# A change to a kernel

A Trainium2 kernel in Tile. Each change is traced through the code before it is run; then its result is given, and at the end why.

## The inputs

From the reference program:

~~~python
D_MODEL = 1024
BATCH = 1
SEQ = 512
DEPTH = 2
HEAD_DIM = 64
A_HEADS = 4
DILATED_PATTERNS = ((128, 1), (512, 4), (2048, 16))
WIN_BLOCK = 64
B_HEADS = 8
MLA_Q_LORA = 384
MLA_KV_LORA = 256
MLA_NOPE = 64
MLA_ROPE = 32
MLA_V = 64
ROPE_THETA = 10000.0
C_HEADS = 4
DIFF_QK = 32
DIFF_V = 64
D_FF = 2816
QUERY_BLOCK = 128
EPS = 1e-6
NEG_INF = -1e30
A_COLS = 3 * A_HEADS * HEAD_DIM
B_COLS = MLA_Q_LORA + MLA_KV_LORA + MLA_ROPE
C_COLS = 2 * (C_HEADS * 2 * DIFF_QK) + C_HEADS * DIFF_V
N_IN = A_COLS + B_COLS + C_COLS
D_MIX = A_HEADS * HEAD_DIM + B_HEADS * MLA_V + C_HEADS * DIFF_V
kernel_name = "hybrid_dilated_mla_diff_macaron_encoder"
_drawn_inputs = setup_inputs
def setup_inputs(seed: int = 0) -> dict:
    key = jax.random.key(seed)
    ks = iter(jax.random.split(key, 32))
    f32 = jnp.float32
    def dense(shape, fan_in):
        return jax.random.normal(next(ks), shape, f32) * (fan_in ** -0.5)
    def gain(shape):
        return 1.0 + 0.02 * jax.random.normal(next(ks), shape, f32)
    return {
        "x": jax.random.normal(next(ks), (BATCH, SEQ, D_MODEL), f32),
        "positions": jnp.broadcast_to(jnp.arange(SEQ, dtype=jnp.int32), (BATCH, SEQ)),
        "ffn1_norm": gain((DEPTH, D_MODEL)),
        "ffn1_w_gate": dense((DEPTH, D_MODEL, D_FF), D_MODEL),
        "ffn1_w_up": dense((DEPTH, D_MODEL, D_FF), D_MODEL),
        "ffn1_w_down": dense((DEPTH, D_FF, D_MODEL), D_FF),
        "mix_norm": gain((DEPTH, D_MODEL)),
        "w_in": dense((DEPTH, D_MODEL, N_IN), D_MODEL),
        "mla_q_norm": gain((DEPTH, MLA_Q_LORA)),
        "mla_w_uq": dense((DEPTH, MLA_Q_LORA, B_HEADS * (MLA_NOPE + MLA_ROPE)), MLA_Q_LORA),
        "mla_kv_norm": gain((DEPTH, MLA_KV_LORA)),
        "mla_w_ukv": dense((DEPTH, MLA_KV_LORA, B_HEADS * (MLA_NOPE + MLA_V)), MLA_KV_LORA),
        "diff_lambda_q1": 0.1 * jax.random.normal(next(ks), (DEPTH, DIFF_QK), f32),
        "diff_lambda_k1": 0.1 * jax.random.normal(next(ks), (DEPTH, DIFF_QK), f32),
        "diff_lambda_q2": 0.1 * jax.random.normal(next(ks), (DEPTH, DIFF_QK), f32),
        "diff_lambda_k2": 0.1 * jax.random.normal(next(ks), (DEPTH, DIFF_QK), f32),
        "diff_head_norm": gain((DEPTH, DIFF_V)),
        "w_out": dense((DEPTH, D_MIX, D_MODEL), D_MIX),
        "ffn2_norm": gain((DEPTH, D_MODEL)),
        "ffn2_w_gate": dense((DEPTH, D_MODEL, D_FF), D_MODEL),
        "ffn2_w_up": dense((DEPTH, D_MODEL, D_FF), D_MODEL),
        "ffn2_w_down": dense((DEPTH, D_FF, D_MODEL), D_FF),
        "final_norm": gain((D_MODEL,)),
    }
def setup_inputs(seed=0):
    import zlib
    import numpy as np
    out = dict(_drawn_inputs(seed))
    spreads = {}
    factors = {'ffn1_norm': 4.17,
     'mix_norm': 2.944,
     'mla_q_norm': 8.0,
     'mla_kv_norm': 8.0,
     'diff_lambda_k2': 4.032,
     'diff_head_norm': 5.375,
     'ffn2_norm': 5.408,
     'final_norm': 2.741}
    for name, (base, spread) in spreads.items():
        noise = np.random.default_rng([zlib.crc32(name.encode()), seed]).standard_normal(out[name].shape)
        drawn = base * np.exp(spread * noise) if base else spread * noise
        out[name] = __import__('jax').numpy.asarray(drawn.astype(out[name].dtype))
    for name, factor in factors.items():
        out[name] = (out[name] * factor).astype(out[name].dtype)
    return out
~~~

## The kernel

This version passes the check below.

~~~python
import math
from contextlib import ExitStack
from functools import partial
import numpy as np
import concourse.bass as bass
import concourse.tile as tile
from concourse import mybir
F32 = mybir.dt.float32
F32R = mybir.dt.float32r
I32 = mybir.dt.int32
AF = mybir.ActivationFunctionType
ALU = mybir.AluOpType
AX = mybir.AxisListType
P = 128
D = 1024
S = 512
DEPTH = 2
DFF = 2816
KD = D // P
QC = S // P
NJ = DFF // P
HJ = NJ // 2
EPS = 1e-6
A_SLOPE = [2.0 ** -(2 * i + 1) for i in range(4)]
C_SLOPE = [2.0 ** -(2 * i + 2) for i in range(4)]
BIG = 3.0e38
G_F1, G_MIX, G_F2, G_FIN, G_Q, G_KV, G_DH = 0, 16, 32, 48, 56, 62, 66
NG = 68
C_ID, C_BONES, C_ONES, C_INV, C_SGN, C_CSC, C_ASC = 0, 128, 256, 384, 385, 386, 388
NCONST = 390
def slowly(steps, n):
    for _ in steps:
        for _ in range(n):
            yield
def finish(steps):
    while True:
        try:
            next(steps)
        except StopIteration as e:
            return e.value
class Kern:
    def __init__(self, ctx, tc, io, out):
        self.tc = tc
        self.nc = tc.nc
        self.io = io
        self.out = out
        pool = lambda name, bufs, **kw: ctx.enter_context(tc.tile_pool(name=name, bufs=bufs, **kw))
        self.keep = pool("keep", 1)
        self.slots = pool("slots", 52)
        self.big = pool("big", 7)
        self.wraw = pool("wraw", 3)
        self.whi = pool("whi", 3)
        self.wlo = pool("wlo", 3)
        self.small = pool("small", 12)
        self.dram = pool("dram", 1, space=bass.MemoryType.DRAM)
        self.psum = pool("psum", 8, space=bass.MemoryType.PSUM)
        self.n = 0
        self.nd, self.ba = [], [[] for _ in range(4)]
        self.running = []
    def name(self, s):
        self.n += 1
        return f"{s}_{self.n}"
    def slot(self, s, dt=F32, parts=P):
        return self.slots.tile([parts, S], dt, tag="s", name=self.name(s))
    def pair(self, s):
        return self.slot(s + "h", F32R), self.slot(s + "l", F32R)
    def bigt(self, s, shape, dt=F32):
        return self.big.tile(shape, dt, tag="b", name=self.name(s))
    def ps(self, s):
        return self.psum.tile([P, S], F32, tag="ps", name=self.name(s))
    def col(self, s, n=1):
        return self.small.tile([P, n], F32, tag=f"c{n}", name=self.name(s))
    def start(self, steps):
        self.running.append(steps)
    def tick(self):
        for g in list(self.running):
            if next(g, 1):
                self.running.remove(g)
    def ticking(self, steps):
        for _ in steps:
            self.tick()
    def settle(self):
        while self.running:
            self.tick()
    def stream(self, blocks):
        self.blocks = blocks
        self.loaded = {}
        self.halves = {}
        self.nload = self.nsplit = self.nget = 0
        self.advance()
    def advance(self, ahead=1):
        nc = self.nc
        while self.nload < len(self.blocks) and self.nload < self.nget + 3:
            src = self.blocks[self.nload]
            t = self.wraw.tile(list(src.shape), F32, tag="w", name=self.name("wr"))
            nc.sync.dma_start(t, src)
            self.loaded[self.nload] = t
            self.nload += 1
        while self.nsplit < self.nload and self.nsplit < self.nget + 1 + ahead:
            t = self.loaded.pop(self.nsplit)
            hi = self.whi.tile(list(t.shape), F32R, tag="w", name=self.name("wh"))
            lo = self.wlo.tile(list(t.shape), F32R, tag="w", name=self.name("wl"))
            nc.scalar.copy(hi, t)
            nc.vector.tensor_tensor(lo, t, hi.bitcast(F32), ALU.subtract)
            self.halves[self.nsplit] = (hi, lo)
            self.nsplit += 1
    def weight(self, ahead=1):
        self.advance(ahead)
        w = self.halves.pop(self.nget)
        self.nget += 1
        return w
    def mm3(self, ps, a, b, first, last):
        mm = self.nc.tensor.matmul
        mm(ps, a[0], b[0], start=first, stop=False)
        mm(ps, a[0], b[1], start=False, stop=False)
        mm(ps, a[1], b[0], start=False, stop=last)
    class Norm:
        pass
    def norm_chunk(self, nm, src, gain, last):
        nc = self.nc
        if gain is not None:
            hi, lo = self.pair("xg")
            nc.scalar.activation(hi, src, AF.Copy, scale=gain)
        sq = self.slot("sq")
        nc.scalar.activation(sq, src, AF.Square)
        yield
        if gain is not None:
            nc.vector.scalar_tensor_tensor(lo, src, gain, hi.bitcast(F32), ALU.mult, ALU.subtract)
            nm.xg.append((hi, lo))
        if nm.acc is None:
            nm.acc = sq
        else:
            nc.gpsimd.tensor_tensor(nm.acc, nm.acc, sq, ALU.add)
        if last:
            yield
            if gain is None or nm.scale:
                nc.scalar.preload_act_table_set("natural_log_exp_and_others")
            r = yield from self.rstd_steps(nm.acc, self.ones, nm.dim)
            if nm.scale:
                nm.rs = self.slot("rs")
                nc.vector.tensor_scalar(nm.rs, r, nm.scale, None, ALU.mult)
            nm.r = r
    def new_norm(self, dim=D, scale=None):
        nm = Kern.Norm()
        nm.xg, nm.acc, nm.r, nm.rc, nm.dim, nm.scale = [], None, None, None, dim, scale
        return nm
    def rstd_steps(self, acc, ones, dim):
        nc = self.nc
        hi, lo = self.pair("ss")
        nc.scalar.copy(hi, acc)
        yield
        nc.vector.tensor_tensor(lo, acc, hi.bitcast(F32), ALU.subtract)
        yield
        ps = self.ps("ssq")
        nc.tensor.matmul(ps, ones, hi, start=True, stop=False)
        nc.tensor.matmul(ps, ones, lo, start=False, stop=True)
        yield
        v = self.slot("var")
        nc.vector.tensor_scalar(v, ps, 1.0 / dim, EPS, ALU.mult, ALU.add)
        yield
        y = self.slot("y")
        nc.scalar.activation(y, v, AF.Ln)
        nc.scalar.activation(y, y, AF.Exp, scale=-0.5)
        yield
        t = self.slot("nt")
        nc.vector.tensor_tensor(t, y, y, ALU.mult)
        nc.vector.tensor_tensor(t, t, v, ALU.mult)
        nc.vector.tensor_scalar(t, t, -0.5, 1.5, ALU.mult, ALU.add)
        r = self.slot("r")
        nc.vector.tensor_tensor(r, t, y, ALU.mult)
        return r
    def rstd(self, acc, ones, dim):
        return finish(self.rstd_steps(acc, ones, dim))
    def split_steps(self, src, s, scale=None, eng=None):
        hi, lo = self.pair(s)
        nc = self.nc
        if scale is None:
            nc.scalar.copy(hi, src)
            yield
            (eng or nc.vector).tensor_tensor(lo, src, hi.bitcast(F32), ALU.subtract)
        else:
            nc.scalar.activation(hi, src, AF.Copy, scale=scale)
            yield
            nc.vector.scalar_tensor_tensor(lo, src, scale, hi.bitcast(F32), ALU.mult, ALU.subtract)
        return hi, lo
    def rcol_steps(self, nm):
        nc = self.nc
        while nm.r is None:
            yield
        ps = self.ps("rc")
        for t in range(QC):
            nc.tensor.transpose(ps[:, t * P:(t + 1) * P], nm.r[:, t * P:(t + 1) * P], self.ident)
        yield
        c = self.col("rcol", 4)
        nc.vector.tensor_copy(c, ps.rearrange("p (t c) -> p t c", t=QC)[:, :, 0])
        nm.rc = c
    def setup(self):
        nc, io, keep = self.nc, self.io, self.keep
        self.x = []
        self.gains = keep.tile([P, NG], F32, name="gains")
        nc.scalar.dma_start(self.gains, io["gains"])
        for k in range(KD):
            t = self.slot("x")
            nc.scalar.dma_start(t, io["xT"][:, k, :])
            self.x.append(t)
        cst = keep.tile([P, NCONST], F32, name="cst")
        nc.scalar.dma_start(cst, io["consts"])
        self.ident = cst[:, C_ID:C_ID + P]
        self.cst = cst
        rep = keep.tile([P, 256], F32R, name="rep")
        nc.vector.tensor_copy(rep, cst[:, C_BONES:C_BONES + 256])
        self.bones = rep[:, 0:P]
        self.ones = rep[:, P:2 * P]
    def setup_angles(self):
        nc, io, keep = self.nc, self.io, self.keep
        cst = self.cst
        self.posr = keep.tile([P, S], I32, name="posr")
        nc.sync.dma_start(self.posr, io["pos"].partition_broadcast(P))
        self.posc = keep.tile([P, QC], I32, name="posc")
        nc.sync.dma_start(self.posc, io["posc"])
        ang = self.slot("ang")
        nc.vector.tensor_copy(ang, self.posr)
        nc.vector.tensor_scalar(ang, ang, cst[:, C_INV:C_INV + 1], None, ALU.mult)
        kk = self.slot("kk")
        magic = 1.5 * 2.0 ** 23
        nc.vector.tensor_scalar(kk, ang, 1.0 / (2 * math.pi), magic, ALU.mult, ALU.add)
        nc.vector.tensor_scalar(kk, kk, magic, None, ALU.subtract)
        c1 = 6.28125
        c2 = float(np.float32(np.floor((2 * math.pi - c1) * 2.0 ** 21) / 2.0 ** 21))
        c3 = 2 * math.pi - c1 - c2
        for c in (c1, c2, c3):
            nc.vector.scalar_tensor_tensor(ang, kk, -c, ang, ALU.mult, ALU.add)
        lim = 3.1415925
        nc.vector.tensor_scalar(ang, ang, lim, -lim, ALU.min, ALU.max)
        self.sinT = keep.tile([P, S], F32, name="sinT")
        self.cosT = keep.tile([P, S], F32, name="cosT")
        nc.scalar.activation(self.sinT, ang, AF.Sin)
        nc.vector.tensor_scalar(self.sinT, self.sinT, cst[:, C_SGN:C_SGN + 1], None, ALU.mult)
        nc.scalar.activation(kk, ang, AF.Sin, scale=0.5)
        nc.vector.tensor_tensor(kk, kk, kk, ALU.mult)
        nc.vector.tensor_scalar(self.cosT, kk, -2.0, 1.0, ALU.mult, ALU.add)
    def setup_bias(self, q):
        nc = self.nc
        d, f, nd = self.slot("di", I32), self.slot("df"), self.slot("nd")
        nc.gpsimd.tensor_tensor(d, self.posr, self.posc[:, q:q + 1].broadcast_to([P, S]), ALU.subtract)
        yield
        nc.vector.tensor_copy(f, d)
        nc.vector.scalar_tensor_tensor(nd, f, -1.0, f, ALU.mult, ALU.min)
        yield
        t = self.dram.tile([P, S], F32, name=f"nd{q}")
        nc.gpsimd.dma_start(t, nd)
        self.nd.append(t)
        for h in range(4):
            b = self.slot("bi")
            nc.gpsimd.dma_start(b, self.io["lncm"][h, :, q, :])
            yield
            nc.gpsimd.tensor_tensor(b, b, nd, ALU.add)
            t = self.dram.tile([P, S], F32, name=f"ba{h}_{q}")
            nc.gpsimd.dma_start(t, b)
            self.ba[h].append(t)
    def setup_all(self):
        self.setup_angles()
        for q in range(QC):
            yield
            yield from self.setup_bias(q)
    def ffn_blocks(self, l, f):
        out = []
        for h in range(2):
            for j in range(HJ):
                for g in range(2):
                    out.append(self.io["wgu"][l, f, h * HJ + j, :, g])
            for m in range(KD):
                out.append(self.io["wdn"][l, f, h, m, :, 0:6])
                out.append(self.io["wdn"][l, f, h, m, :, 6:11])
        return out
    def product(self, ps, w, rhs, ks, first, last, i0=0):
        for k in ks:
            self.mm3(ps, (w[0][:, k - i0, :], w[1][:, k - i0, :]), rhs[k], k == first, k == last)
            if k % 2:
                self.tick()
    def gate_steps(self, nm, pss, hi, lo):
        nc = self.nc
        while nm.r is None:
            yield
        t = self.slot("t1")
        nc.vector.tensor_tensor(t, pss[0], nm.r, ALU.mult)
        yield
        nc.scalar.activation(t, t, AF.Silu)
        yield
        nc.vector.tensor_tensor(t, pss[1], t, ALU.mult)
        yield
        nc.scalar.copy(hi, t)
        yield
        nc.vector.tensor_tensor(lo, t, hi.bitcast(F32), ALU.subtract)
    def down_steps(self, nm, m, ps, after):
        nc = self.nc
        t = self.slot("dt")
        nc.vector.tensor_tensor(t, ps, nm.rs, ALU.mult)
        nc.vector.tensor_tensor(self.x[m], self.x[m], t, ALU.add)
        yield
        if after:
            yield from after(m)
    def ffn(self, nm, after, task=None):
        for half in range(2):
            hh = [self.bigt("hh", [P, 4, S], F32R) for _ in range(3)]
            hl = [self.bigt("hl", [P, 4, S], F32R) for _ in range(3)]
            h = [(hh[k // 4][:, k % 4, :], hl[k // 4][:, k % 4, :]) for k in range(HJ)]
            for j in range(HJ):
                if j == 1 and task and half == 0:
                    self.start(slowly(task, 6))
                w = [self.weight()]
                pss = [self.ps("gu"), self.ps("gu")]
                self.product(pss[0], w[0], nm.xg, range(KD - 1), 0, KD - 1)
                w.append(self.weight())
                self.product(pss[1], w[1], nm.xg, range(KD - 1), 0, KD - 1)
                for g in range(2):
                    self.product(pss[g], w[g], nm.xg, [KD - 1], 0, KD - 1)
                self.start(self.gate_steps(nm, pss, *h[j]))
            if half == 1:
                nm.xg = None
            for m in range(KD):
                ps = self.ps("dn")
                for c in range(2):
                    w = self.weight()
                    self.product(ps, w, h, range(6 * c, 6 + 5 * c), 0, HJ - 1, 6 * c)
                self.start(self.down_steps(nm, m, ps, after if half == 1 else None))
    def scores(self, q, k, rows, qc):
        ps = self.ps("sc")
        c = slice(qc * P, (qc + 1) * P)
        self.mm3(ps, (q[0][rows, c], q[1][rows, c]), (k[0][rows, :], k[1][rows, :]), True, True)
        return ps
    def biased_max(self, ps, bias, scale):
        p, nm = self.slot("p"), self.col("nm")
        self.nc.vector.tensor_tensor_reduce(p, ps, bias, -scale, BIG, ALU.add, ALU.min, accum_out=nm)
        return p, p, nm, -1.0
    def plain_max(self, ps):
        nm = self.col("nm")
        self.nc.vector.tensor_reduce(nm, ps, AX.X, ALU.max, negate=True)
        return None, ps, nm, 1.0
    def exp(self, e):
        p, src, nm, scale = e
        if p is None:
            p = self.slot("p")
        s = self.col("s")
        self.nc.scalar.activation(p, src, AF.Exp, bias=nm, scale=scale, accum_out=s)
        return p, s
    def new_pt(self):
        return (self.bigt("pth", [P, QC, S], F32R), self.bigt("ptl", [P, QC, S], F32R))
    def turn(self, u, pt):
        nc = self.nc
        ps = self.ps("tr")
        for k in range(QC):
            c = slice(k * P, (k + 1) * P)
            nc.tensor.transpose(ps[:, c], u["p"][:, c], self.ident)
        c = slice(u["qc"] * P, (u["qc"] + 1) * P)
        u["t"] = (pt[0][:, :, c], pt[1][:, :, c], ps.rearrange("p (k c) -> p k c", k=QC))
    def turned_hi(self, u):
        hi, lo, src = u["t"]
        self.nc.scalar.copy(hi, src)
    def turned_lo(self, u):
        hi, lo, src = u["t"]
        self.nc.vector.tensor_tensor(lo, src, hi.bitcast(F32), ALU.subtract)
    def weigh(self, v, par, pt, o, odd, light):
        nc = self.nc
        ps = self.ps("av")
        c = slice(odd * P, (odd + 1) * P)
        for k in range(QC):
            nc.tensor.matmul(ps, v[:, par, k, c], pt[0][:, k, :], start=(k == 0), stop=False)
            nc.tensor.matmul(ps, v[:, par, k, c], pt[1][:, k, :], start=False, stop=(k == QC - 1))
        yield
        mine, other = (slice(64, 128), slice(0, 64)) if odd else (slice(0, 64), slice(64, 128))
        if light:
            t = self.slot("ot")
            nc.scalar.copy(t[mine, :], ps[other, :])
            nc.scalar.copy(o[mine, :], ps[mine, :])
            yield
            nc.gpsimd.tensor_tensor(o[mine, :], t[mine, :], o[mine, :], ALU.add)
        else:
            nc.scalar.copy(o[mine, :], ps[other, :])
            yield
            nc.vector.tensor_tensor(o[mine, :], ps[mine, :], o[mine, :], ALU.add)
        yield
    def put_v(self, v, kc, ps, rc):
        nc = self.nc
        src = ps.rearrange("p (a e c) -> p a e c", e=2, c=64)
        dst = v[:, :, kc, :].rearrange("p a (f c) -> p a f c", f=4)
        hi = dst[:, :, 0:4:3, :]
        lo = dst[:, :, 1:3, :]
        nc.scalar.activation(hi, src, AF.Copy, scale=rc)
        yield
        for e in range(2):
            nc.vector.scalar_tensor_tensor(lo[:, :, e, :], src[:, :, e, :], rc, hi[:, :, e, :].bitcast(F32),
                                           ALU.mult, ALU.subtract)
    def mix_blocks(self, l):
        io = self.io
        out = [io["wf"][l, t] for t in range(9, 13)]
        out += [io["wv"][l, :, 2 * i:2 * i + 2] for i in range(4)]
        out += [io["wf"][l, t] for t in range(4, 9)]
        out += [io["wkpe"][l]]
        out += [io["wf"][l, t] for t in range(4)]
        out += [io["wuq"][l, :, 4:6], io["wkvv"][l], io["wkvn"][l], io["wuq"][l, :, 0:2], io["wuq"][l, :, 2:4]]
        out += [io["wo"][l, m] for m in range(KD)]
        return out
    def project(self, nm, act, cols=P):
        w = self.weight()
        ps = self.ps("pj")
        for k in range(KD):
            self.mm3(ps[0:cols], (w[0][:, k, :], w[1][:, k, :]), nm.xg[k], k == 0, k == KD - 1)
            if k % 2:
                yield
        self.start(self.projected(nm, ps, act, cols))
    def projected(self, nm, ps, act, n):
        while nm.r is None:
            yield
        t = self.slot("pt")
        self.nc.vector.tensor_tensor(t[0:n], ps[0:n], nm.r[0:n], ALU.mult)
        yield
        yield from act(t)
    def rope_steps(self, t, n, s):
        nc = self.nc
        sh = self.slot("rsh")
        nc.vector.stream_shuffle(sh[0:n], t[0:n], list(range(16, 32)) + list(range(16)))
        yield
        nc.gpsimd.tensor_tensor(sh[0:n], sh[0:n], self.sinT[0:n], ALU.mult)
        nc.gpsimd.tensor_tensor(t[0:n], t[0:n], self.cosT[0:n], ALU.mult)
        nc.gpsimd.tensor_tensor(t[0:n], t[0:n], sh[0:n], ALU.add)
        yield
        hi, lo = self.pair(s)
        nc.scalar.copy(hi[0:n], t[0:n])
        yield
        nc.vector.tensor_tensor(lo[0:n], t[0:n], hi[0:n].bitcast(F32), ALU.subtract)
        return hi, lo
    def lam_steps(self, l, res):
        nc = self.nc
        lam_init = 0.8 - 0.6 * math.exp(-0.3 * l)
        lv = self.slot("lv")
        nc.sync.dma_start(lv[:, 0:128], self.io["lams"][l:l + 1, :].partition_broadcast(P))
        yield
        yield
        e = self.col("le", 2)
        lam = self.col("lam", 2)
        junk = self.slot("junk")
        for i in range(2):
            nc.vector.tensor_tensor_reduce(junk[:, 0:32], lv[:, 64 * i:64 * i + 32], lv[:, 64 * i + 32:64 * i + 64],
                                           1.0, 0.0, ALU.mult, ALU.add, accum_out=e[:, i:i + 1])
        yield
        nc.scalar.activation(e, e, AF.Exp)
        yield
        nc.vector.tensor_tensor(lam[:, 0:1], e[:, 1:2], e[:, 0:1], ALU.subtract)
        nc.vector.tensor_scalar(lam[:, 0:1], lam[:, 0:1], lam_init, None, ALU.subtract)
        nc.vector.tensor_scalar(lam[:, 1:2], self.gains[:, G_DH + l:G_DH + l + 1], 1.0 - lam_init, None, ALU.mult)
        res["nlam"], res["gdh"] = lam[:, 0:1], lam[:, 1:2]
    def mix(self, l, nm, after):
        nc, io = self.nc, self.io
        g = self.gains
        bt = {}
        ab, cb = {}, {}
        def keep_split(d, key, scale=None):
            def act(t):
                d[key] = yield from self.split_steps(t, key[0], scale)
            return act
        nq, nkv = self.new_norm(384, 96 ** -0.5), self.new_norm(256)
        def keep_norm(n, base, t, last):
            return lambda x: self.norm_chunk(n, x, g[:, base + t:base + t + 1], last)
        def keep_rope(t):
            bt["krot"] = yield from self.rope_steps(t, 32, "krot")
        self.start(self.rcol_steps(nm))
        for t in range(2):
            self.ticking(self.project(nm, keep_split(cb, ("q", t), self.cst[:, C_CSC + t:C_CSC + t + 1])))
        self.start(self.lam_steps(l, bt))
        for t in range(2):
            self.ticking(self.project(nm, keep_split(cb, ("k", t))))
        va = self.bigt("va", [P, 2, QC, 256], F32R)
        vc = self.bigt("vc", [P, 2, QC, 256], F32R)
        pv = [self.ps("pv") for _ in range(QC)]
        for i in range(4):
            w = self.weight()
            for t in range(QC):
                c = slice(t * P, (t + 1) * P)
                for kk in range(2):
                    k = 2 * i + kk
                    self.mm3(pv[t], (nm.xg[k][0][:, c], nm.xg[k][1][:, c]), (w[0][:, kk, :], w[1][:, kk, :]),
                             k == 0, k == KD - 1)
                if i == 3:
                    self.start(self.put_v(va, t, pv[t][:, 0:256], nm.rc[:, t:t + 1]))
                    self.start(self.put_v(vc, t, pv[t][:, 256:512], nm.rc[:, t:t + 1]))
                self.tick()
        def fill():
            for t in range(3):
                yield from self.project(nm, keep_norm(nq, G_Q + 3 * l, t, t == 2))
            for t in range(2):
                yield from self.project(nm, keep_norm(nkv, G_KV + 2 * l, t, t == 1))
            self.start(self.rcol_steps(nkv))
            yield from self.project(nm, keep_rope, 32)
            for t in range(2):
                yield from self.project(nm, keep_split(ab, ("q", t), self.cst[:, C_ASC + t:C_ASC + t + 1]))
            for t in range(2):
                yield from self.project(nm, keep_split(ab, ("k", t)))
            nm.xg = nm.acc = None
        filler = [fill()]
        mixed = {}
        outs = {}
        def middle(u):
            rs = []
            for p, s in u["e"]:
                ri = self.col("ri")
                nc.vector.reciprocal(ri, s)
                rs.append(ri)
            p = u["p"] = u["e"][0][0]
            if len(rs) == 2:
                nc.vector.tensor_tensor(rs[1], rs[1], bt["nlam"], ALU.mult)
            for (q, s), ri in zip(u["e"], rs):
                nc.gpsimd.tensor_scalar(q, q, ri, 1.0, ALU.mult, ALU.mult)
            if len(rs) == 2:
                nc.gpsimd.tensor_tensor(p, p, u["e"][1][0], ALU.add)
        def head_a(h):
            pr, odd = divmod(h, 2)
            rows = slice(64 * odd, 64 * odd + 64)
            st = {}
            def load(u):
                u["b"] = self.slot("bias")
                nc.sync.dma_start(u["b"], self.ba[h][u["qc"]])
            def front(u):
                u["e"] = [self.biased_max(self.scores(ab["q", pr], ab["k", pr], rows, u["qc"]), u["b"], A_SLOPE[h])]
            def post():
                if not odd:
                    outs["a", pr] = self.slot("oa")
                o = outs["a", pr]
                yield from self.weigh(va, pr, st["pt"], o, odd, True)
                if odd:
                    mixed[pr] = yield from self.split_steps(o, "ma", eng=nc.gpsimd)
            return st, load, front, post
        def head_c(h):
            pr, odd = divmod(h, 2)
            st = {}
            def load(u):
                u["b"] = self.slot("bias")
                nc.sync.dma_start(u["b"], self.nd[u["qc"]])
            def front(u):
                u["e"] = []
                for c in range(2):
                    rows = slice(64 * odd + 32 * c, 64 * odd + 32 * c + 32)
                    u["e"].append(self.biased_max(self.scores(cb["q", pr], cb["k", pr], rows, u["qc"]), u["b"], C_SLOPE[h]))
            def post():
                if not odd:
                    outs["c", pr] = self.slot("oc")
                o = outs["c", pr]
                yield from self.weigh(vc, pr, st["pt"], o, odd, False)
                if odd:
                    sq = self.slot("sq")
                    nc.scalar.activation(sq, o, AF.Square)
                    r = yield from self.rstd_steps(sq, self.bones, 64)
                    nc.vector.scalar_tensor_tensor(o, o, bt["gdh"], r, ALU.mult, ALU.mult)
                    yield
                    mixed[6 + pr] = yield from self.split_steps(o, "mc")
            return st, load, front, post
        def prep_v(t):
            w = bt["wv"]
            c = slice(t * P, (t + 1) * P)
            ps = self.ps("pv")
            for k in range(2):
                self.mm3(ps, (nkv.xg[k][0][:, c], nkv.xg[k][1][:, c]), (w[0][:, k, :], w[1][:, k, :]), k == 0, k == 1)
            yield
            for i in range(2):
                yield from self.put_v(bt["vb"][i], t, ps[:, 256 * i:256 * i + 256], nkv.rc[:, t:t + 1])
        def prep_rope(t):
            w = bt["wr"]
            ps = self.ps("qr")
            for k in range(3):
                self.mm3(ps, (w[0][:, t, k, :], w[1][:, t, k, :]), nq.xg[k], k == 0, k == 2)
            yield
            qt = self.slot("qt")
            nc.vector.tensor_tensor(qt, ps, nq.rs, ALU.mult)
            bt["qrot"].append((yield from self.rope_steps(qt, P, "qrot")))
        def prep_pair(pr):
            wk, wq, qrot, krot = bt["wk"], bt["wq", pr // 2], bt["qrot"], bt["krot"]
            ps = self.ps("qn")
            for k in range(3):
                self.mm3(ps, (wq[0][:, pr % 2, k, :], wq[1][:, pr % 2, k, :]), nq.xg[k], k == 0, k == 2)
            yield
            qe = self.slot("qe")
            nc.vector.tensor_tensor(qe, ps, nq.rs, ALU.mult)
            ps = self.ps("kn")
            for k in range(2):
                self.mm3(ps, (wk[0][:, pr, k, :], wk[1][:, pr, k, :]), nkv.xg[k], k == 0, k == 1)
            yield
            ke = self.slot("ke")
            nc.vector.tensor_tensor(ke, ps, nkv.r, ALU.mult)
            qe = yield from self.split_steps(qe, "qe", eng=nc.gpsimd)
            ke = yield from self.split_steps(ke, "ke", eng=nc.gpsimd)
            qo, ko = self.pair("qo"), self.pair("ko")
            for i in range(2):
                b = 64 * (pr % 2)
                for dst, src in ((qo[i][0:64], qe[i][64:128]), (ko[i][0:64], ke[i][64:128]),
                                 (qe[i][64:96], qrot[pr // 2][i][b:b + 32]),
                                 (qo[i][64:96], qrot[pr // 2][i][b + 32:b + 64]),
                                 (ke[i][64:96], krot[i][0:32]), (ko[i][64:96], krot[i][0:32])):
                    nc.sync.dma_start(dst.bitcast(F32), src.bitcast(F32))
            bt["qk", 2 * pr], bt["qk", 2 * pr + 1] = (qe, ke), (qo, ko)
        def head_b(h):
            pr, odd = divmod(h, 2)
            st = {}
            def front(u):
                q, k = bt["qk", h]
                u["e"] = [self.plain_max(self.scores(q, k, slice(0, 96), u["qc"]))]
            def post():
                if not odd:
                    outs["b", pr] = self.slot("ob")
                o = outs["b", pr]
                yield from self.weigh(bt["vb"][pr // 2], pr % 2, st["pt"], o, odd, True)
                if odd:
                    mixed[2 + pr] = yield from self.split_steps(o, "mb", eng=nc.gpsimd)
            return st, None, front, post
        units = []
        for hd in [head_c(h) for h in range(4)] + [head_a(h) for h in range(4)] + [head_b(h) for h in range(8)]:
            for qc in range(QC):
                units.append({"qc": qc, "head": hd})
        def prep_chain():
            while filler:
                yield
            bt["wr"] = self.weight(0)
            yield
            yield
            bt["wv"] = self.weight(0)
            bt["qrot"] = []
            for t in range(2):
                self.start(prep_rope(t))
                yield
            bt["vb"] = [self.bigt("vb", [P, 2, QC, 256], F32R) for _ in range(2)]
            for t in range(QC):
                self.start(prep_v(t))
                yield
            bt["wk"] = self.weight(0)
            yield
            for pr in range(4):
                if pr % 2 == 0:
                    bt["wq", pr // 2] = self.weight(0)
                    yield
                    yield
                while bt["i"] < 23 + 8 * pr or len(bt["qrot"]) < 2:
                    yield
                self.start(prep_pair(pr))
        self.start(prep_chain())
        n = len(units)
        FILL = lambda i: 3 if i < 0 else 2
        at = lambda j: units[j] if 0 <= j < n else None
        for i in range(-5, n + 4):
            bt["i"] = i
            u = at(i + 5)
            if u and u["head"][1]:
                u["head"][1](u)
            u = at(i + 1)
            if u:
                middle(u)
            u = at(i + 2)
            if u:
                u["e"] = [self.exp(e) for e in u["e"]]
            u = at(i - 1)
            if u:
                self.turned_lo(u)
            u = at(i + 3)
            if u:
                u["head"][2](u)
            u = at(i)
            if u:
                st = u["head"][0]
                if u["qc"] == 0:
                    st["pt"] = self.new_pt()
                self.turn(u, st["pt"])
                self.turned_hi(u)
            u = at(i - 2)
            if u and u["qc"] == QC - 1:
                self.start(u["head"][3]())
            for _ in range(FILL(i)):
                if filler and next(filler[0], 1):
                    filler.clear()
            self.tick()
        order = [0, 1, 6, 7, 2, 3, 4, 5]
        xs = {}
        def load_x(m):
            if m < KD:
                xs[m] = self.slot("x")
                nc.sync.dma_start(xs[m], self.xd[m])
        def add_steps(m, ps):
            nc.vector.tensor_tensor(xs[m], xs[m], ps, ALU.add)
            self.x[m] = xs[m]
            yield
            yield from after(m)
        for m in range(3):
            load_x(m)
        for m in range(KD):
            load_x(m + 3)
            w = self.weight()
            ps = self.ps("po")
            for i, k in enumerate(order):
                while k not in mixed:
                    self.tick()
                self.mm3(ps, (w[0][:, k, :], w[1][:, k, :]), mixed[k], i == 0, i == KD - 1)
                if i % 2:
                    self.tick()
            self.start(add_steps(m, ps))
    def run(self):
        nc, g = self.nc, self.gains_cols
        blocks = []
        for l in range(DEPTH):
            blocks += self.ffn_blocks(l, 0) + self.mix_blocks(l) + self.ffn_blocks(l, 1)
        self.setup()
        self.stream(blocks)
        self.xd = [self.dram.tile([P, S], F32, name=f"xd{k}") for k in range(KD)]
        nm = self.new_norm(scale=0.5)
        for k in range(KD):
            self.start(self.norm_chunk(nm, self.x[k], g(G_F1, k), k == KD - 1))
            self.tick()
        self.tick()
        def follow(base, scale=None, store=False):
            nxt = self.new_norm(scale=scale)
            def after(m):
                if store:
                    nc.sync.dma_start(self.xd[m], self.x[m])
                yield from self.norm_chunk(nxt, self.x[m], None if base is None else g(base, m), m == KD - 1)
                if store:
                    self.x[m] = None
            return nxt, after
        for l in range(DEPTH):
            nxt, after = follow(G_MIX + 8 * l, None, True)
            self.ffn(nm, after, self.setup_all() if l == 0 else None)
            nm = nxt
            nxt, after = follow(G_F2 + 8 * l, 0.5)
            self.mix(l, nm, after)
            nm = nxt
            nxt, after = follow(G_F1 + 8 * (l + 1), 0.5) if l + 1 < DEPTH else follow(None)
            self.ffn(nm, after)
            nm = nxt
        self.settle()
        for k in range(KD):
            o = self.slot("out")
            nc.vector.scalar_tensor_tensor(o, self.x[k], g(G_FIN, k), nm.r, ALU.mult, ALU.mult)
            nc.sync.dma_start(self.out[:, k, :], o)
    def gains_cols(self, base, k):
        return self.gains[:, base + k:base + k + 1]
def emit(tc, io, out):
    with ExitStack() as ctx, tc.manual_schedule():
        Kern(ctx, tc, io, out).run()
def host_layout(inp):
    f = {k: np.asarray(v) for k, v in inp.items()}
    ca = np.ascontiguousarray
    a = {}
    a["xT"] = ca(f["x"][0].T.reshape(KD, P, S).transpose(1, 0, 2))
    pos = f["positions"].astype(np.int32, copy=False)
    a["pos"] = ca(pos.reshape(1, S))
    a["posc"] = ca(pos.reshape(QC, P).T)
    def gu(w):
        return w.reshape(DEPTH, KD, P, NJ, P).transpose(0, 3, 2, 1, 4)
    a["wgu"] = ca(np.stack([np.stack([gu(f[n + "_w_gate"]), gu(f[n + "_w_up"])], axis=3)
                            for n in ("ffn1", "ffn2")], axis=1))
    a["wdn"] = ca(np.stack([f[n + "_w_down"].reshape(DEPTH, 2, HJ, P, KD, P).transpose(0, 1, 4, 3, 2, 5)
                            for n in ("ffn1", "ffn2")], axis=1))
    w = f["w_in"].reshape(DEPTH, KD, P, -1).transpose(0, 2, 1, 3)
    feats = [0, 128, 256, 384] + [768 + P * i for i in range(5)] + [1440 + P * i for i in range(4)]
    a["wf"] = ca(np.stack([w[..., c:c + P] for c in feats], axis=1))
    a["wkpe"] = ca(w[..., 1408:1440])
    a["wv"] = ca(np.concatenate([w[..., 512:768], w[..., 1952:2208]], axis=-1))
    uq = f["mla_w_uq"].reshape(DEPTH, 3, P, 8, 96)
    nope = uq[..., :64].reshape(DEPTH, 3, P, 4, P)
    rope = uq[..., 64:].reshape(DEPTH, 3, P, 2, P)
    a["wuq"] = ca(np.concatenate([nope, rope], axis=3).transpose(0, 2, 3, 1, 4))
    ukv = f["mla_w_ukv"].reshape(DEPTH, 2, P, 8, 128)
    a["wkvn"] = ca(ukv[..., :64].reshape(DEPTH, 2, P, 4, P).transpose(0, 2, 3, 1, 4))
    a["wkvv"] = ca(ukv[..., 64:].reshape(DEPTH, 2, P, 512).transpose(0, 2, 1, 3))
    a["wo"] = ca(f["w_out"].reshape(DEPTH, KD, P, KD, P).transpose(0, 3, 2, 1, 4))
    def cols(v):
        return v.reshape(-1, P).T
    dh = f["diff_head_norm"]
    a["gains"] = ca(np.concatenate([
        cols(f["ffn1_norm"]), cols(f["mix_norm"]), cols(f["ffn2_norm"]), cols(f["final_norm"]),
        cols(f["mla_q_norm"]), cols(f["mla_kv_norm"]), np.concatenate([dh, dh], axis=1).T], axis=1))
    a["lams"] = ca(np.concatenate([f["diff_lambda_q1"], f["diff_lambda_k1"],
                                   f["diff_lambda_q2"], f["diff_lambda_k2"]], axis=1))
    c = np.zeros((P, NCONST), np.float32)
    p = np.arange(P)
    c[:, C_ID:C_ID + P] = np.eye(P)
    c[:, C_BONES:C_BONES + P] = (p[:, None] // 64) == (p[None, :] // 64)
    c[:, C_ONES:C_ONES + P] = 1.0
    inv = np.float32(10000.0) ** (-np.arange(16, dtype=np.float32) / np.float32(16))
    c[:, C_INV] = inv[p % 16]
    c[:, C_SGN] = np.where(p % 32 < 16, -1.0, 1.0)
    for t in range(2):
        c[:, C_CSC + t] = [32 ** -0.5 / C_SLOPE[2 * t + i // 64] for i in range(P)]
        c[:, C_ASC + t] = [0.125 / A_SLOPE[2 * t + i // 64] for i in range(P)]
    a["consts"] = c
    d = np.abs(np.arange(S)[:, None] - np.arange(S)[None, :])
    n = (d <= 64) * 1 + ((d % 4 == 0) & (d <= 256)) * 1 + (d % 16 == 0) * 1
    ln = np.where(n > 0, np.log(np.maximum(n, 1)), -1e30).astype(np.float32)
    ln = ln.reshape(QC, P, S).transpose(1, 0, 2)
    a["lncm"] = np.stack([ln * np.float32(1.0 / s) for s in A_SLOPE])
    return a
def kernel(**inputs):
    import concourse.bacc as _bacc
    from concourse.bass_utils import run_bass_kernel_spmd as _run
    nc = _bacc.Bacc("TRN2", target_bir_lowering=False, num_devices=1)
    arrays, io = {}, {}
    for name, a in host_layout(inputs).items():
        arrays[f"in_{name}_dram"] = a
        io[name] = nc.dram_tensor(f"in_{name}_dram", a.shape, mybir.dt.from_np(a.dtype), kind="ExternalInput").ap()
    out = nc.dram_tensor("out_0_dram", (P, KD, S), F32, kind="ExternalOutput").ap()
    with tile.TileContext(nc) as tc:
        emit(tc, io, out)
    r = _run(nc, [arrays], core_ids=[0])
    y = r.results[0]["out_0_dram"]
    return np.ascontiguousarray(y.transpose(1, 0, 2).reshape(1, D, S).transpose(0, 2, 1))
~~~

## The check

Each version is built for the chip and then run in the instruction-level simulator with its race detector on. The run must end, and the outputs must be finite and agree with the reference within bounds. A version can fail by a data race, a semaphore race, a deadlock, NaN or inf, wrong values, a read of memory that it has not written, or a refusal by the build. The simulator fills memory that was never written with NaN and refuses most reads of bytes that still belong to an earlier tile. Tile gives a tile its slot at its first write; tiles of one tag take their slots in the order in which the code first writes them, while other ready work may be reordered; a deadlock over slots is found when the kernel is built.

## Change 1, to the kernel above

~~~diff
--- before.py
+++ after.py
@@ -397,8 +397,8 @@
         out += [io["wv"][l, :, 2 * i:2 * i + 2] for i in range(4)]
         out += [io["wf"][l, t] for t in range(4, 9)]
         out += [io["wkpe"][l]]
-        out += [io["wf"][l, t] for t in range(4)]
-        out += [io["wuq"][l, :, 4:6], io["wkvv"][l], io["wkvn"][l], io["wuq"][l, :, 0:2], io["wuq"][l, :, 2:4]]
+        out += [io["wf"][l, 0], io["wf"][l, 2], io["wuq"][l, :, 4:6], io["wf"][l, 1], io["wf"][l, 3]]
+        out += [io["wkvn"][l], io["wuq"][l, :, 0:2], io["wkvv"][l], io["wuq"][l, :, 2:4]]
         out += [io["wo"][l, m] for m in range(KD)]
         return out
     def project(self, nm, act, cols=P):
@@ -494,9 +494,26 @@
             yield from self.project(nm, keep_rope, 32)
             for t in range(2):
                 yield from self.project(nm, keep_split(ab, ("q", t), self.cst[:, C_ASC + t:C_ASC + t + 1]))
-            for t in range(2):
                 yield from self.project(nm, keep_split(ab, ("k", t)))
+                if t == 0:
+                    bt["wr"] = self.weight()
+                    for i in range(2):
+                        self.start(prep_rope(i))
+                        yield
+                        yield
             nm.xg = nm.acc = None
+            bt["wk"] = self.weight()
+            bt["wq", 0] = self.weight(0)
+            yield
+            self.start(prep_pair(0))
+            while bt["i"] < 18:
+                yield
+            bt["wv"] = self.weight(0)
+            yield
+            yield
+            for t in range(QC):
+                self.start(prep_v(t))
+                yield
         filler = [fill()]
         mixed = {}
         outs = {}
@@ -555,6 +572,8 @@
                     mixed[6 + pr] = yield from self.split_steps(o, "mc")
             return st, load, front, post
         def prep_v(t):
+            if t == 0:
+                bt["vb"] = [self.bigt("vb", [P, 2, QC, 256], F32R) for _ in range(2)]
             w = bt["wv"]
             c = slice(t * P, (t + 1) * P)
             ps = self.ps("pv")
@@ -564,6 +583,8 @@
             for i in range(2):
                 yield from self.put_v(bt["vb"][i], t, ps[:, 256 * i:256 * i + 256], nkv.rc[:, t:t + 1])
         def prep_rope(t):
+            if t == 0:
+                bt["qrot"] = []
             w = bt["wr"]
             ps = self.ps("qr")
             for k in range(3):
@@ -586,8 +607,12 @@
             yield
             ke = self.slot("ke")
             nc.vector.tensor_tensor(ke, ps, nkv.r, ALU.mult)
-            qe = yield from self.split_steps(qe, "qe", eng=nc.gpsimd)
-            ke = yield from self.split_steps(ke, "ke", eng=nc.gpsimd)
+            sq, sk = self.split_steps(qe, "qe", eng=nc.gpsimd), self.split_steps(ke, "ke", eng=nc.gpsimd)
+            next(sq)
+            next(sk)
+            yield
+            qe, ke = finish(sq), finish(sk)
+            yield
             qo, ko = self.pair("qo"), self.pair("ko")
             for i in range(2):
                 b = 64 * (pr % 2)
@@ -615,32 +640,6 @@
         for hd in [head_c(h) for h in range(4)] + [head_a(h) for h in range(4)] + [head_b(h) for h in range(8)]:
             for qc in range(QC):
                 units.append({"qc": qc, "head": hd})
-        def prep_chain():
-            while filler:
-                yield
-            bt["wr"] = self.weight(0)
-            yield
-            yield
-            bt["wv"] = self.weight(0)
-            bt["qrot"] = []
-            for t in range(2):
-                self.start(prep_rope(t))
-                yield
-            bt["vb"] = [self.bigt("vb", [P, 2, QC, 256], F32R) for _ in range(2)]
-            for t in range(QC):
-                self.start(prep_v(t))
-                yield
-            bt["wk"] = self.weight(0)
-            yield
-            for pr in range(4):
-                if pr % 2 == 0:
-                    bt["wq", pr // 2] = self.weight(0)
-                    yield
-                    yield
-                while bt["i"] < 23 + 8 * pr or len(bt["qrot"]) < 2:
-                    yield
-                self.start(prep_pair(pr))
-        self.start(prep_chain())
         n = len(units)
         FILL = lambda i: 3 if i < 0 else 2
         at = lambda j: units[j] if 0 <= j < n else None
@@ -671,6 +670,11 @@
             u = at(i - 2)
             if u and u["qc"] == QC - 1:
                 self.start(u["head"][3]())
+            if i >= 25 and i % 8 == 1 and i < 48:
+                pr = i // 8 - 2
+                if pr == 2:
+                    bt["wq", 1] = self.weight(0)
+                self.start(prep_pair(pr))
             for _ in range(FILL(i)):
                 if filler and next(filler[0], 1):
                     filler.clear()
~~~

### Trace

1. Hunks in order.
 - `mix_blocks`: the tail of the block order becomes wf0, wf2, wuq[4:6], wf1, wf3, wkvn, wuq[0:2], wkvv, wuq[2:4], then wo. Touches the `wraw`, `whi` and `wlo` rings (3 slots each).
 - `fill`: interleaves q and k, takes `wr`, starts `prep_rope`, then takes `wk` and `wq0`, starts `prep_pair(0)`, waits for `bt["i"]` of 18, takes `wv`, starts `prep_v`.
 - `prep_v`, `prep_rope`: `bt["vb"]` and `bt["qrot"]` are made at t == 0. Tags `b` (7) and `s` (52).
 - `prep_pair`: both splits run side by side, with `finish`.
 - `prep_chain` removed, with its waits on `filler`, on `bt["i"] < 23 + 8 * pr` and on two `qrot` entries.
 - Loop: `prep_pair(1..3)` starts at i = 25, 33, 41; `wq1` is taken at 33.

2. Does each `weight()` receive its own block? The projections take wf4..8, wkpe, wf0 (q0) and wf2 (k0). Next come `wr` = wuq[4:6], wf1 (q1), wf3 (k1), `wk` = wkvn, `wq0` = wuq[0:2], `wv` = wkvv. `pr = i // 8 - 2` gives 1, 2, 3 at i = 25, 33, 41, and `if pr == 2` takes wuq[2:4]. The list and the calls agree, and the shapes match the indexing `[:, t, k, :]`, `[:, pr, k, :]`, `[:, k, :]`.

3. When does `fill` reach each place? It gets 3 calls per trip for i = -5..-1 (calls 1..15), then calls 16+2i and 17+2i. A `project` yields four times. Six projects fill calls 1..24; q0 takes 25..28 and k0 29..32. Call 33 (i = 8) takes `wr` and starts rope 0; call 35 (i = 9) starts rope 1. q1 runs 37..40 and k1 41..44. Call 45 (i = 14) takes `wk` and `wq0`; call 46 (i = 15) starts `prep_pair(0)`. At i = 18 `wv` is taken, and the `prep_v` starts fall two each at i = 19 and 20.

4. Is anything read before Python or the chip has it? The third nq projection's `projected` starts at call 13 (i = -1); ticks give nq.xg at 1 and `nq.rs` at 7. `prep_rope(0)` reads xg at tick 8 and `nq.rs` at tick 9. `nkv.r` comes at tick 10; `prep_pair(0)` reads it at 17, and `prep_v` reads `nkv.rc` from 20. `krot` finishes at tick 8. The two `qrot` entries append at ticks 12 and 13, rope 0 first; `prep_pair(0)` indexes `qrot[0]` at 19.
 `bt["vb"]` is made on the first step of `prep_v(0)`, which precedes any use after the yield. `ab["k",0]` is complete at tick 10 and first read by `front` of unit 16 at i = 13; `ab["k",1]` at tick 16, read at i = 21.

5. Are the removed waits replaced? `qk` for heads 0 and 1 is set at tick 19, and unit 32 fronts at i = 29. Pair 1: tick 29 against i = 37. Pair 2: 37 against 45. Pair 3: 45 against 53. In the new split, `next(sq)` emits the ScalarE copy, and `finish(sq)` emits the GpSimd subtract with the original `qe` still held as the generator's source, returning (hi, lo). Operands are in SBUF, so GpSimd's lack of a PSUM path does not matter.

6. Can the weight ring of three lock? `wr` is fully read by tick 9. Call 37 splits wf3 beside wf1; call 41 splits `wk` beside wf3; call 45 splits `wq0`. At i = 18 `weight(0)` splits only `wv`: three live (`wk`, `wq0`, `wv`). `wq1` is split at i = 33, after `prep_v` emitted its reads by tick 20 and `prep_pair(1)` its `wq0` reads at tick 25. Raw tiles waiting then are at most three. Room exists each time.

7. Does `vb` fit tag `b`? `vc` is last read by head 3's `weigh` at tick 17, and `while bt["i"] < 18` holds `wv` back until then. `vb[0]` is first written at tick 20, `vb[1]` at 21. Live then: `va`, two pairs of `pt`, two `vb` = 7 of 7. It fits without slack.

8. Does the earlier rope work overflow the 52 slots of tag `s`? Only tiles still to be accessed later in the code can block. At `front`, C units hold p tiles 1+1+2+2 and 3 biases: 9.
 - i = 10: nm.xg 16, nm.r 1, cb pair one 4, nq.xg and rs 7, nkv.xg 4 with v and y 2, krot 2, q0 pair 2, k0's t and hi 2, oc 1, rope 0's qt and rsh 2, plus 9: 52.
 - tick 10: 50 after the turn. nt brings 51, v is released, and r stays at 51; then 49 with `nkv.r`, 48 after rope 0 drops rsh, 50 with rope 1's two.
 - i = 11: 16+1+4+7+5+2+4+1, rope 0's qt 1, rope 1's two, plus 9: 52.
 - i = 12: 51 at the first p; the second scores read cb for the last time before the second p, so 48 follows. xg then drains from call 41.
 - i = 13: about 47.
 The peak is 52 of 52. It fits, and every release waited on comes from an instruction written earlier, so no cycle forms.

9. Do pairs prepared early press on the slots later? At tick 19: nq 7, nkv 5, krot 2, qrot 4, ab 8, pair eight, C outputs about 3, p and bias 5: about 42. At tick 35: about 41, since `qrot[0]` ends with pair 1 and the C and A operands are gone. Below 52.

10. PSUM: `prep_v` holds its bank over four ticks, so four live at ticks 20..22. Adding `tr`, `av` and head 3's `ssq` gives 7 of 8. At ticks 8..11 the count is smaller, because rope 0's bank is consumed by its multiply before rope 1's next allocation matters. Two accumulating matmul groups never share a bank at once, since each has a `ps` tile of its own and each `ps` tile is a whole one. As the Trainium skill's PSUM page states, engine access must be kept apart by bank and quadrant; here the dependencies are carried through whole-bank tiles.

11. The `qo`/`ko` DMAs and the later matmuls are ordered through tile tracking; the skill's DMA page warns that a shared queue gives no order, and nothing here relies on queue order. `qe[64:96]` is overwritten after it was a DMA source, an overlap on the same tile and therefore tracked.

12. Weighing: block order, readiness and weight ring all close. The riskiest change is the earlier `qt`/`rsh`/`qrot` allocation, bringing tag `s` to exactly 52 at i = 10 and 11; the release of `rsh` after `nc.gpsimd.tensor_tensor(t[0:n], t[0:n], sh[0:n], ALU.add)` keeps it there. Next is `vb`, closed by `while bt["i"] < 18`. A miscount of one in step 8 could mean a stall or a deadlock at build. The forecast is a pass.

Verdict before the run: it passes the check (chance of passing: 77 in 100).

### Result

The version passed the check.

## Why change 1 passed

A near version deadlocked:

~~~text
DeadlockException: Deadlock detected!
Tile ptl_844_4197 (needed by I-4249, InstTensorTensor from kernel.py::362) is waiting for a slot of tag 'b' of pool 'big' (bufs=7); all of that tag's slots are held by pth_783_3992, pth_843_4196, ptl_784_3993, va_475_2863, vb_822_4130, vb_823_4131, vc_476_2864.
Tile kn_865_4281 (needed by I-4282, InstMatmult from kernel.py::114) is waiting for a slot of tag 'ps' of pool 'psum' (bufs=8); all of that tag's slots are held by pv_824_4132, pv_835_4167, pv_836_4174, pv_853_4225, qn_854_4232, sc_858_4250, tr_845_4198, tr_861_4257.
If the tiles on a line above must be live at the same time, raise bufs= for their tag or give some of them another tag.
[cut]
~~~

From that version to this one:

~~~diff
--- before.py
+++ after.py
@@ -399,5 +399,5 @@
         out += [io["wkpe"][l]]
         out += [io["wf"][l, 0], io["wf"][l, 2], io["wuq"][l, :, 4:6], io["wf"][l, 1], io["wf"][l, 3]]
-        out += [io["wkvv"][l], io["wkvn"][l], io["wuq"][l, :, 0:2], io["wuq"][l, :, 2:4]]
+        out += [io["wkvn"][l], io["wuq"][l, :, 0:2], io["wkvv"][l], io["wuq"][l, :, 2:4]]
         out += [io["wo"][l, m] for m in range(KD)]
         return out
@@ -503,11 +503,16 @@
                         yield
             nm.xg = nm.acc = None
-            bt["wv"] = self.weight()
+            bt["wk"] = self.weight()
+            bt["wq", 0] = self.weight(0)
+            yield
+            self.start(prep_pair(0))
+            while bt["i"] < 18:
+                yield
+            bt["wv"] = self.weight(0)
+            yield
+            yield
             for t in range(QC):
                 self.start(prep_v(t))
                 yield
-            bt["wk"] = self.weight()
-            bt["wq", 0] = self.weight()
-            self.start(prep_pair(0))
         filler = [fill()]
         mixed = {}
~~~

The near run points to tag `b`, with 7 slots. `vc` is read for the last time when head 3's `weigh` is emitted at tick 17, after `post` starts at i = 17. `while bt["i"] < 18` puts `wv` at i = 18 and the first `vb` writes at ticks 20 and 21. By then the live tiles are `va`, two `pt` pairs and two `vb`: 7.

In the near version `bt["wv"] = self.weight()` runs at call 45 (i = 14), so `vb` is written from tick 15. Its message lists the holders: `va`, `vc`, two `vb`, head 3's pair (likely 783/784) and `pth_843`. I-4249, the `turned_lo` at i = 17, cannot place `ptl_844`.

The second message line likely closes the cycle. The `put_v` subtracts that would free the `pv` banks come behind I-4249 on Vector, and `tr_845` is likely the bank I-4249 itself reads. `kn_865` therefore gets no bank, and head 3's `weigh`, which would free `vc`, is written after that matmul.

The rule, that a slot returns only after its last access and is taken at first write, comes from Tile's stated behaviour and the message. In the first kernel `prep_chain` delayed the first `vb` write to tick 18.

On a chip. No chip run of this version is shown, and a pass in the simulator leaves that open.

The trace in hindsight. The forecast was right. Step 7 decided it: the count of seven and the gate at 18 both recount. Step 12 ranks tag `s` first and `vb` second, while the near run failed on tag `b` with PSUM banks full as well. Step 10's count of seven banks, with four `pv` live at ticks 20 to 22, recounts. The near message also ties the PSUM tag to tag `b`, a link the trace did not draw.

The result settles that the build found no slot cycle and that weights and operands arrive in order. It does not confirm the exact peak of 52 in step 8, nor that one more tile would deadlock (not run). Step 9's totals are estimates.

To carry over. When preparation work is moved earlier in a software-pipelined Tile kernel, compare the first write of each new tile with the last read of the tile whose slot it needs, and check whether that read stands behind another full tag, here PSUM, on the same engine.
